# A change to a kernel

A Trainium2 kernel in raw Bass. Each change is traced through the code before it is run; then its result is given, and at the end why.

## The inputs

From the reference program:

~~~python
D_MODEL = 1024
BATCH = 1
SEQ = 256
DEPTH = 2
GRID_W = 64
CTX_LEN = 256
HEAD_DIM = 64
MIX_WIDTH = D_MODEL
RET_WIDTH = MIX_WIDTH // 4
SSD_WIDTH = MIX_WIDTH // 2
NA_WIDTH = MIX_WIDTH - RET_WIDTH - SSD_WIDTH
RET_HEADS = RET_WIDTH // HEAD_DIM
RET_DK = HEAD_DIM
SSD_HEADS = SSD_WIDTH // HEAD_DIM
SSD_HEADDIM = HEAD_DIM
SSD_GROUPS = 2
SSD_STATE = 64
SSD_CONV = 3
NA_HEADS = NA_WIDTH // HEAD_DIM
NA_WIN_ROWS = 8
NA_WIN_COLS = 16
NA_QBLOCK_COLS = 16
NA_KEY_COLS = NA_QBLOCK_COLS + NA_WIN_COLS
SCAN_CHUNK = 128
N_EXPERTS = 16
N_GROUPS = 4
EXPERTS_PER_GROUP = N_EXPERTS // N_GROUPS
TOP_K = 2
D_EXPERT = D_MODEL // 2
ROPE_BASE = 10000.0
EPS = 1e-6
IN_COLS = 4 * RET_WIDTH + 2 * SSD_WIDTH + 2 * SSD_GROUPS * SSD_STATE + 2 * SSD_HEADS + 3 * NA_WIDTH
SSD_XBC = SSD_WIDTH + 2 * SSD_GROUPS * SSD_STATE
SSD_XB = SSD_WIDTH + SSD_GROUPS * SSD_STATE
kernel_name = "hybrid_prefix_retention_ssd_natten_moe"
~~~

The reference program's inputs, by name, type and shape:

~~~text
x: float32 [1, 256, 1024]
c: float32 [1, 1024]
ctx: float32 [1, 256, 1024]
c_ctx: float32 [1024]
w_mod: float32 [2, 1024, 6144]
b_mod: float32 [2, 6144]
norm_mix: float32 [2, 1024]
norm_ffn: float32 [2, 1024]
w_in: float32 [2, 1024, 3088]
w_out: float32 [2, 1024, 1024]
ret_decay_f: float32 [2, 4]
ret_decay_b: float32 [2, 4]
ssd_conv_w: float32 [2, 3, 768]
ssd_conv_b: float32 [2, 768]
ssd_dt_bias_f: float32 [2, 8]
ssd_dt_bias_b: float32 [2, 8]
ssd_a_log_f: float32 [2, 8]
ssd_a_log_b: float32 [2, 8]
ssd_d: float32 [2, 8]
ssd_norm: float32 [2, 512]
na_q_norm: float32 [2, 64]
na_k_norm: float32 [2, 64]
na_rpb: float32 [2, 4, 15, 31]
router_w: float32 [1024, 16]
router_b: float32 [16]
w_gate: float32 [2, 16, 1024, 512]
w_up: float32 [2, 16, 1024, 512]
w_down: float32 [2, 16, 512, 1024]
~~~

## The kernel

This version passes the check below. Parts that the changes do not touch are left out, as marked.

~~~python
from contextlib import ExitStack
from dataclasses import dataclass
import math
import numpy as np
import concourse.bass as bass
from concourse import mybir
F32 = mybir.dt.float32
U32 = mybir.dt.uint32
I32 = mybir.dt.int32
ALU = mybir.AluOpType
ACT = mybir.ActivationFunctionType
AX = mybir.AxisListType
P = 128
D = 1024
KD = D // P
DEPTH = 2
GRID = 64
CTX = 256
SEQ = 256
TOK = CTX + SEQ
NT = TOK // P
HD = 64
RET_H, SSD_H, NA_H = 4, 8, 4
# ... lines 24 to 27 left out
EPS = 1e-6
# ... lines 29 to 38 left out
N_OUT = 2
SLOT = 4096
C_ID, C_LE, C_GT, C_GE, C_LT, C_ONE, C_DRET = (P * i for i in range(7))
# ... lines 42 to 52 left out
def shape_constants():
# ... lines 54 to 64 left out
    for n in range(2):
        t = np.arange(P) + n * P
        for axis, pos in enumerate((t // GRID, t % GRID)):
# ... lines 68 to 78 left out
def trunk(nc, ins, out):
    x, ctx_in = ins["x"], ins["ctx"]
    es = ExitStack()
    with es:
        sems = {}
        def S(name):
            if name not in sems:
                sems[name] = es.enter_context(nc.semaphore(name))
            return sems[name]
        def per_layer(name, l):
            T = len(tiles(l))
            jobs = in_jobs(l)
# ... lines 91 to 97 stand in the diff
                "vw_dve": 6, "st_pe": 6, "h_dve": 6, "mix_tr": KD, "mixT": KD,
                "diag0": len(segs(l)), "row0": len(segs(l)), "diag1": len(segs(l)), "row1": len(segs(l)),
                "ld_rowp": 16, "ld_bias": 16, "ld_nvw": 16, "nv_pe": NT, "nv_act": NT // 2,
            }
            table.update(dict.fromkeys(("sc_pe", "sl_dve", "mret_dve", "v_pool", "y_pe", "comb_dve", "dx_pool", "yz_dve",
                                        "yss_act", "gn_ms", "gn_rs", "na_out"), T))
            table.update(dict.fromkeys(("mf_dve", "mb_pool", "diag_pe"), 2 * T))
            table.update(dict.fromkeys(("s_pe", "mx_dve", "p_act", "pt_pe", "pt_dve", "pv_pe"), NA_H * T))
            table.update({"turn_pe": KD, "turn_act": KD, "f_stored": 16, "chosen_dve": 1, "pos_pe": 1, "rounds_dve": 1, "order_dve": 1})
# ... lines 107 to 113 stand in the diff
        def sb(name, *shape):
            return es.enter_context(nc.sbuf_tensor(name, [P, *shape], F32))
        h = sb("h", NT, D)
        featT = sb("featT", KD, TOK)
        tokA = sb("tokA", NT, D)
        ring = sb("ring", 2, SLOT)
        const = sb("const", N_CONST)
        colp = sb("colp", DEPTH, N_COLP)
        condT = sb("condT", KD, 2)
        silT = sb("silT", KD, 32)
        mod = sb("mod", DEPTH, 48, 2)
        modA = sb("modA", DEPTH, 2, KD, 2)
        rw = sb("rw", KD + 1, NE)
        rb = sb("rb", NE)
        stat = sb("stat", 24)
        stat2 = sb("stat2", 24)
# ... lines 130 to 132 left out
        rounds = es.enter_context(nc.sbuf_tensor("rounds", [P, 2 * DEPTH], I32))
# ... lines 134 to 170 left out
        xpad = carve(6, 2, CTX + 2)
# ... lines 172 to 187 left out
        diag = carve(2, D)
        grow = carve(2, D)
# ... lines 190 to 195 left out
        bias = carve(NA_H, 6, GRID)
# ... lines 197 to 211 left out
        rows = tokA.rearrange("p t d -> p (t d)")
        buffers = [slots[2], slots[3], ring[:, 1, :], slots[4], slots[5], ring[:, 0, :], featT.rearrange("p k c -> p (k c)"), rows]
# ... lines 214 to 218 left out
        Xg = carve(1, D)
# ... lines 220 to 255 left out
        ps = es.enter_context(nc.psum_tensor("ps", [P, 8, 512], F32))
        ident = const[:, C_ID:C_ID + P]
# ... lines 258 to 287 left out
        def tiles(l):
            return list(range(NT)) if l < DEPTH - 1 else [2, 3]
        def in_jobs(l):
            jobs = [("bc_dt", "f", 4, "A"), ("bc_dt", "f", 5, "A"), ("bc_dt", "dt", 0, "A")]
            jobs += [("x", "f", 0, "A"), ("fold", "fold", 0, "D")]
            jobs += [("x", "f", f, "A") for f in range(1, 4)]
            jobs += [("ret_qk", "t", t, "D") for t in range(NT)]
            jobs += [("na_qk", "t", t, "D") for t in range(NT)]
# ... lines 296 to 301 left out
        def cols_needed(l, piece, t):
            full = l < DEPTH - 1 or t >= 2
# ... lines 304 to 311 left out
        def segs(l):
            return [0, 1] if l < DEPTH - 1 else [1]
        def dve_jobs_done(l, name, i):
            jobs = in_jobs(l)
            n = next(n for n, q in enumerate(jobs) if q[0] == name and q[2] == i and q[3] == "D")
# ... lines 317 to 319 left out
        for l in range(DEPTH):
            STREAMS.append([(l, n) for n in range(N_FIRST, N_MOD)]
                           + [(l + 1, n) for n in range(N_FIRST) if l + 1 < DEPTH])
# ... lines 323 to 330 left out
        def mod_copy(l, u):
            if l > 0 and u < mods_in_scan(l):
                return tokA[:, u % 4, 768:768 + mod_width(l)]
            at = 512 * (u % 4)
            return featT.rearrange("p k c -> p (k c)")[:, at:at + mod_width(l)]
# ... lines 336 to 350 left out
        def static_pieces():
            p = []
            for l in range(DEPTH):
                if l == 0:
                    p += [("mod", *q) for q in STREAMS[0]]
                p += [("in", l, n) for n in range(N_IN)]
                p += [("mod", *q) for q in STREAMS[l + 1]]
                p += [("out", l, n) for n in range(N_OUT)]
# ... lines 359 to 362 left out
        def stream_of(piece):
            return next(n for n, q in enumerate(STREAMS) if piece[1:] in q)
# ... lines 365 to 367 left out
        def use_of(piece):
            kind, l, n = piece
            if kind == "mod":
                st = stream_of(piece)
                return "mod_pe", st, (STREAMS[st].index((l, n)) + 1) * 512 // mod_width(st)
            if kind == "in":
                return "in_pe", l, 1 + max(i for i, j in enumerate(in_jobs(l)) if j[0] == IN_PIECES[n][0])
            return "out_pe", l, N_OUT * (len(tiles(l)) - 1) + n + 1
        def before(piece):
            ps_ = static_pieces()
            same = [q for q in ps_[:ps_.index(piece)] if slot_of(q) == slot_of(piece)]
# ... lines 379 to 384 stand in the diff
            T = len(tiles(l))
            return (first * (2 * NT // 4) + n_round * (2 * T // 4) + (q // 4 + 1)) * 16
        def ended(l, first, n_round, n):
            return first * NT + n_round * len(tiles(l)) + n
# ... lines 389 to 391 left out
        class Plan:
# ... lines 393 to 411 left out
            def unit_of(self, q):
                return next(u for u, qs in enumerate(self.units()) if q in qs)
# ... lines 414 to 425 left out
        PLANS = [Plan(*TIERS[l], ORDERS[l], (NE - 2, NE - 1) if l == DEPTH - 1 else ()) for l in range(DEPTH)]
        assert all(p.small(NE - 1) for p in PLANS)
        for q in PLANS[DEPTH - 1].joined:
            assert PLANS[DEPTH - 1].small(q) and PLANS[DEPTH - 1].ranks[q] == q
# ... lines 430 to 459 left out
        rows_in = [nc.dram_tensor(f"ffn_rows{l}", (P * len(tiles(l)), D), F32, kind="Internal").ap() for l in range(DEPTH)]
        rows_out = [nc.dram_tensor(f"expert_rows{l}", (PLANS[l].no_row() + 1, D), F32, kind="Internal").ap() for l in range(DEPTH)]
        block = es.enter_context(nc.Block())
        @block.sync
        def _(sp):
            sp.dma_start(const[:, :], ins["consts"]).then_inc(S("ld_const"), 16)
            sp.dma_start(condT[:, :, :], ins["condT"]).then_inc(S("ld_cond"), 16)
            for l in range(DEPTH):
# ... lines 468 to 481 left out
            def layer_rows(l):
                rp = ins["rowp"]
                sp.dma_start(rowp, bass.AP(rp.tensor, l * N_ROWP, [[0, P], [1, N_ROWP]])).then_inc(S("ld_rowp"), 16)
                sp.dma_start(bias.rearrange("p a b c -> p (a b c)"), ins["bias"][l]).then_inc(S("ld_bias"), 16)
            for l in range(DEPTH):
                nt = len(tiles(l))
                mine = [q for q in static_pieces() if l == (max(stream_of(q) - 1, 0) if q[0] == "mod" else q[1])]
                if l > 0:
                    sp.wait_ge(S("up_pe"), (first + R) * NE)
                for m, piece in enumerate(mine):
# ... lines 492 to 500 left out
                    if piece == ("mod", *STREAMS[l + 1][3]):
# ... lines 502 to 516 left out
                for n in range(N_OUT):
# ... lines 518 to 526 left out
                more = sp.value_load(rounds[0:1, DEPTH + l:DEPTH + l + 1], min_val=0, max_val=2 * nt)
# ... lines 528 to 561 left out
            sp.wait_ge(S("no_row"), 16 * DEPTH)
            for t in range(2):
                sp.wait_ge(S("h_end"), summed(DEPTH - 1, first, R, 1 - t))
# ... lines 565 to 567 left out
        def _(pe):
            mm = nc.tensor.matmul
            tr = nc.tensor.transpose
# ... lines 571 to 580 left out
            def mod_unit(l, u):
                n, c = divmod(u * mod_width(l), 512)
                q = ("mod", *STREAMS[l][n])
# ... lines 584 to 599 left out
            def modulation(l):
                pe.wait_ge(S("sil"), 1)
                for u in range(mod_units(l)):
                    mod_unit(l, u)
                    if u == 1:
# ... lines 605 to 617 stand in the diff
            def project(l):
                jobs = in_jobs(l)
                pe.wait_ge(S("a_evac"), upto("a_evac", l, KD // 2))
                pe.wait_ge(S("a_evac_dve"), upto("a_evac_dve", l, KD // 2))
                for n, (name, kind, i, _) in enumerate(jobs):
# ... lines 623 to 634 left out
                    if kind == "f":
                        c = P * (i % 4)
                        lo = 0 if (l < DEPTH - 1 or i != 5) else CTX
                        for k in range(KD):
                            o = mm(bank[:, lo:TOK], W[:, k, c:c + P], featT[:, k, lo:TOK],
                                   start=k == 0, stop=k == KD - 1)
                    elif kind == "dt":
                        for k in range(KD):
                            g = 32 * (k % 4)
                            o = mm(bank[g:g + 32, :], W[:, k, 240:272], featT[:, k, :], start=k < 4, stop=k >= 4)
# ... lines 645 to 648 left out
                    else:
                        lo, hi = cols_needed(l, name, i)
                        for k in range(KD):
                            o = mm(bank[:, lo:hi], featT[:, k, P * i:P * i + P], W[:, k, lo:hi],
# ... lines 653 to 660 left out
            def turn_scan_operands(l):
                pe.wait_ge(S("in_dve"), upto("in_dve", l, dve_jobs_done(l, "ret_qk", NT - 1)))
                for n, f in enumerate((4, 0, 1, 2, 3)):
# ... lines 664 to 667 left out
                    for t in range(NT):
                        i = tr(ps[:, 4 + n % 2, P * t:P * t + P], src[:, P * t:P * t + P], ident)
                    i.then_inc(S("x_tr"), 1)
                for t in range(NT):
# ... lines 672 to 675 left out
                    for b in range(0 if full else 2, 4):
                        i = tr(ps[:, 6 + t % 2, P * b:P * b + P], qk[:, t, P * b:P * b + P], ident)
                    i.then_inc(S("ret_tr"), 1)
            def turn_na_operands(l):
# ... lines 680 to 682 left out
                for t in range(NT):
# ... lines 684 to 687 left out
                    for b in range(0 if full else 2, 4):
                        i = tr(ps[:, 6 + t % 2, P * b:P * b + P], nqk[:, t, P * b:P * b + P], ident)
                    i.then_inc(S("naT_tr"), 1)
            def decay_sums(l):
# ... lines 692 to 694 left out
                for n, (tri, a) in enumerate(((LE, f), (GE, b), (GT, f), (LT, b))):
                    mm(ps[:, 4, 48 * n:48 * n + 48], tri, a, start=True, stop=True)
                mm(ps[:, 4, 192:288], ONE, Aall[:, :, :], start=True, stop=True).then_inc(S("cum_pe"), 1)
            def states(l):
                pe.wait_ge(S("x_evac"), upto("x_evac", l, 5))
                pe.wait_ge(S("ret_evac"), upto("ret_evac", l, NT))
                for n, (d, t) in enumerate(STATE_STEPS):
# ... lines 702 to 717 left out
            def scan_tile(l, n, t):
# ... lines 719 to 743 left out
                for d in dirs_of(t):
# ... lines 745 to 750 left out
                    for r in range(RET_H):
                        s = slice(64 * (r % 2), 64 * (r % 2) + 64)
# ... lines 753 to 774 left out
            def scan(l):
# ... lines 776 to 782 left out
                for n, t in enumerate(tiles(l)):
                    scan_tile(l, n, t)
            def na_values(l, ts):
                pe.wait_ge(S("ld_nvw"), upto("ld_nvw", l, 16))
                for t in ts:
                    for k in range(KD):
                        i = mm(ps[:, 6 + t // 2, 256 * (t % 2):256 * (t % 2) + 256], featT[:, k, P * t:P * t + P], nvw[:, k, :],
                               start=k == 0, stop=k == KD - 1)
                    i.then_inc(S("nv_pe"), 1)
            def attention(l):
                un = att_units(l)
                pe.wait_ge(S("comb_dve"), upto("comb_dve", l, len(tiles(l))))
                def scores(n):
                    t, hd = un[n]
                    s = slice(64 * (hd % 2), 64 * (hd % 2) + 64)
                    keys = TOK if t >= 2 else CTX
# ... lines 799 to 803 left out
                    if lat:
                        j = 2 - 2 * (t - 2)
                        pe.wait_ge(S("ld_bias"), upto("ld_bias", l, 16))
                        i = mm(ps[:, n % 2, CTX:TOK], ident, bias[:, hd, j:j + 4, :], start=False, stop=True)
                    i.then_inc(S("s_pe"), 1)
                def turn(n):
# ... lines 810 to 814 left out
                    for b in range(nk):
                        i = tr(ps[:, 2 + n % 2, P * b:P * b + P], Pm[:, n % 2, P * b:P * b + P], ident)
# ... lines 817 to 844 left out
            def output(l):
                ts = tiles(l)
                pe.wait_ge(S("na_out"), upto("na_out", l, len(ts)))
                for k in range(KD):
                    if k >= 2:
                        pe.wait_ge(S("mixT"), upto("mixT", l, k - 1))
                    for t in ts:
                        i = tr(ps[:, 6 + k % 2, P * t:P * t + P], tokA[:, t, P * k:P * k + P], ident)
                    i.then_inc(S("mix_tr"), 1)
                gate_rows(l, 0)
                pe.wait_ge(S("mixT"), upto("mixT", l, KD))
                pe.wait_ge(S("mod_evac"), upto("mod_evac", l + 1, 1))
                n = 0
                for half in range(N_OUT):
# ... lines 859 to 864 stand in the diff
                            pe.wait_ge(S("res_dve"), upto("res_dve", l, n - 1))
                        for k in range(KD):
                            i = mm(ps[:, 4 + n % 2, :], featT[:, k, P * t:P * t + P], piece(p)[:, k, :],
# ... lines 868 to 877 stand in the diff
                               start=True, stop=True)
# ... lines 879 to 886 stand in the diff
                for k in range(KD):
                    g = 32 * (k % 4)
                    i = mm(ps[g:g + 32, 0, P * ts[0]:TOK], rw[:, k:k + 2, :], featT[:, k, P * ts[0]:TOK],
                           start=k < 4, stop=k >= 4)
# ... lines 891 to 896 left out
            def turn_back(l):
                for k in range(KD):
# ... lines 899 to 902 left out
                    for t in tiles(l):
                        i = tr(ps[:, 4 + k % 4, P * t:P * t + P], featT[:, k, P * t:P * t + P], ident)
# ... lines 905 to 911 left out
            def experts(l):
# ... lines 913 to 922 left out
                def turn_x(r, u):
# ... lines 924 to 926 left out
                    for k in range(KD):
                        o = tr(ps[:, 5 + k // 4, P * (k % 4):P * (k % 4) + P], gathered[u % 2][:, P * k:P * k + P], ident)
# ... lines 929 to 955 left out
                def turn_h(r, q):
# ... lines 957 to 959 left out
                    for b in range(plan.columns(q) // P):
                        o = tr(ps[:, 2, P * b:P * b + P], hp[:, P * b:P * b + P], ident)
# ... lines 962 to 986 left out
                def turn_slots(r):
                    pe.wait_ge(S("row_steps"), r.all * 23 + (n_round * 4 + 26))
                    pe.wait_ge(S("who_dve"), r.heads + (len(units) + 1))
                    for j in range(2):
                        for i in range(T):
                            c = P * (T * j + i)
                            o = tr(ps[:, 7, c:c + P], slot_gate[:, j, i, :], ident)
                    o.then_inc(S("join_pe"), 1)
                def join(r, q):
# ... lines 996 to 998 left out
                    for i in range(T):
                        for half in range(2):
                            s = slice(64 * half, 64 * half + 64)
# ... lines 1002 to 1005 left out
                pe.wait_ge(S("row1"), upto("row1", l, len(segs(l))))
# ... lines 1007 to 1037 left out
            for l in range(DEPTH):
                norm_transpose(l, "a", range(NT), range(4 if l == 0 else 0, KD))
                project(l)
                scan(l)
                na_values(l, range(NT - 1))
# ... lines 1043 to 1049 stand in the diff
                experts(l)
        @block.scalar
        def _(act):
            A = nc.scalar.activation
# ... lines 1054 to 1062 left out
            def mod_rows(l, units):
                for u in units:
                    act.wait_ge(S("mod_pe"), upto("mod_pe", l, u + 1))
                    A(mod_copy(l, u), mod_row(l, u), ACT.Identity).then_inc(S("mod_row"), 1)
            def square_rows(l, which, ts):
                for t in ts:
# ... lines 1069 to 1082 stand in the diff
                    i.then_inc(S(which + "_evac"), 1)
            def project(l):
                jobs = in_jobs(l)
                act.wait_ge(S("pad_zero"), upto("pad_zero", l, 1))
                for n, (name, kind, i, eng) in enumerate(jobs):
# ... lines 1088 to 1099 left out
                    if kind == "f":
                        if l < DEPTH - 1 or i != 5:
                            A(xpad[:, i, :, 1:CTX + 1], heads(bank, 2), ACT.Identity).then_inc(S("in_act"), 1)
                        else:
                            A(xpad[:, i, 1, 1:CTX + 1], bank[:, CTX:TOK], ACT.Identity).then_inc(S("in_act"), 1)
                    elif kind == "dt":
                        A(dtT, bank, ACT.Identity).then_inc(S("in_act"), 1)
                    elif name == "ret_vg":
                        o = A(ret(XV[:, i, :], HD).rearrange("p g (j c) -> p j g c", j=2),
                              bank[:, 0:256].rearrange("p (j g c) -> p j g c", j=2, g=2), ACT.Identity)
                        if i in tiles(l):
                            o = A(tokA[:, i, 0:256], bank[:, 256:512], ACT.Silu)
                        o.then_inc(S("in_act"), 1)
                    else:
                        A(tokA[:, i, 256:768], bank, ACT.Silu).then_inc(S("in_act"), 1)
                    if (name, i) == ("z", tiles(l)[len(tiles(l)) // 2 - 1]):
                        turn_na_operands(l)
            def convolved(l):
                for n, f in enumerate((4, 5, 0, 1, 2, 3)):
                    act.wait_ge(S("conv_dve"), upto("conv_dve", l, n + 1))
                    dst = xT[:, f, :] if f < 4 else BCT[:, f - 4, :]
                    if f == 5 and l == DEPTH - 1:
                        dst = dst[:, CTX:TOK]
# ... lines 1123 to 1130 left out
            def turn_scan_operands(l):
                for n, f in enumerate((4, 0, 1, 2, 3)):
# ... lines 1133 to 1136 left out
                    A(dst, src, ACT.Identity).then_inc(S("x_evac"), 1)
                for t in range(NT):
                    lo = 0 if t in tiles(l) else 2
                    act.wait_ge(S("ret_tr"), upto("ret_tr", l, t + 1))
                    A(retT[:, lo:4, P * t:P * t + P], heads(ps[:, 6 + t % 2, :], 4)[:, lo:4, :],
                      ACT.Identity).then_inc(S("ret_evac"), 1)
            def turn_na_operands(l):
                for t in range(NT):
                    lo = 0 if t in tiles(l) else 2
                    act.wait_ge(S("naT_tr"), upto("naT_tr", l, t + 1))
                    A(naT[:, lo:4, P * t:P * t + P], heads(ps[:, 6 + t % 2, :], 4)[:, lo:4, :],
                      ACT.Identity).then_inc(S("naT_evac"), 1)
            def softplus(l):
# ... lines 1150 to 1152 left out
                link(A(dta[:, :, :], dta[:, :, :], ACT.Exp, scale=-1.0))
                A(dta[:, :, :], dta[:, :, :], ACT.Ln, bias=1.0).then_inc(S("dt_ln"), 1)
            def scan(l):
# ... lines 1156 to 1169 left out
                for n in range(len(ts)):
# ... lines 1171 to 1173 left out
                    A(heads(sq, 2), ssd(line(y2), HD), ACT.Square,
                      accum_out=stat[:, 8 + n:9 + n]).then_inc(S("yss_act"), 1)
# ... lines 1176 to 1178 left out
            def na_values(l):
                for b in range(NT // 2):
                    act.wait_ge(S("nv_pe"), upto("nv_pe", l, 2 * b + 2))
                    A(nav[:, 2 * b:2 * b + 2, :], heads(ps[:, 6 + b, :], 2), ACT.Identity).then_inc(S("nv_act"), 1)
            def attention(l):
                for n, (t, hd) in enumerate(att_units(l)):
                    keys = TOK if t >= 2 else CTX
# ... lines 1186 to 1188 left out
                    A(Pm[:, n % 2, 0:keys], ps[:, n % 2, 0:keys], ACT.Exp, bias=nmx[:, n:n + 1],
                      accum_out=nsum[:, n:n + 1]).then_inc(S("p_act"), 1)
                    mod_rows(l + 1, mod_at(l + 1, "unit", n))
            def mixT(l):
                ts = tiles(l)
                lo, hi = P * ts[0], P * ts[-1] + P
                for k in range(KD):
                    act.wait_ge(S("mix_tr"), upto("mix_tr", l, k + 1))
                    A(featT[:, k, lo:hi], ps[:, 6 + k % 2, lo:hi], ACT.Identity).then_inc(S("mixT"), 1)
            def gate_rows(l, which):
                act.wait_ge(S(f"row{which}_pe"), upto(f"row{which}_pe", l, 1))
                for seg in segs(l):
                    A(grow[:, seg, :], flat(2 * seg, 1024), ACT.Identity).then_inc(S(f"row{which}"), 1)
            def affinities(l):
# ... lines 1203 to 1205 left out
                A(affT[:, P * ts[0]:TOK], ps[:, 0, P * ts[0]:TOK], ACT.Identity).then_inc(S("rt_act"), 1)
            def sigmoids(l):
                ts = tiles(l)
                act.wait_ge(S("rt_tr"), upto("rt_tr", l, 1))
# ... lines 1210 to 1216 stand in the diff
                    A(tokA[:, ts[0]:NT, P * k:P * k + P], heads(ps[:, 4 + k % 4, :], NT)[:, ts[0]:NT, :],
                      ACT.Identity).then_inc(S("turn_act"), 1)
                act.wait_ge(S("turn_act"), upto("turn_act", l, KD))
                act.dma_start(rows_in[l].rearrange("(t p) d -> p t d", p=P), tokA[:, ts[0]:NT, :]
                              ).then_inc(S("f_stored"), 16)
            def experts(l):
# ... lines 1223 to 1228 left out
                def turned_x(r, u):
# ... lines 1230 to 1232 left out
                    A(XT[:, u % 2, :, :], heads(flat(5, 1024), KD), ACT.Identity).then_inc(S("xT_act"), 1)
# ... lines 1234 to 1239 left out
                def turned_h(r, q):
# ... lines 1241 to 1245 left out
                    A(H_[:, 0:n, :], heads(ps[:, 2, 0:P * n], n), ACT.Identity).then_inc(S("hT_act"), 1)
# ... lines 1247 to 1259 left out
                with act.Fori(0, R) as n_round:
# ... lines 1261 to 1263 left out
                    for q in range(NE):
# ... lines 1265 to 1274 left out
                        if plan.joined and q == NE - 4:
                            act.wait_ge(S("join_pe"), n_round * 3 + 1)
                            A(slot_rows.rearrange("p j t s -> p (j t s)"), ps[:, 7, :], ACT.Identity).then_inc(S("slots_act"), 1)
                    if not plan.joined:
                        store(r, NE - 1)
                    for i in range(0 if plan.joined else T):
                        t = t0 + i
                        act.wait_ge(S(f"back{2 * i % 4}"), backs(l, 2 * i, first, n_round))
                        A(tokA[:, t, :], back[2 * i % 4], ACT.Identity, scale=gate2[:, 1, t:t + 1]).then_inc(S("half_act"), 1)
            for l in range(DEPTH):
                if l == 0:
                    act.wait_ge(S("ld_h"), 32)
                square_rows(l, "a", range(NT))
                if l == 0:
                    mod_rows(0, range(mod_units(0)))
                norm_evac(l, "a", range(NT))
                project(l)
                scan(l)
                na_values(l)
# ... lines 1294 to 1300 stand in the diff
                turn_back(l)
                experts(l)
        @block.vector
        def _(dve):
# ... lines 1305 to 1313 left out
            def modulation(l):
                dve.wait_ge(S("ld_colp"), 16 * DEPTH)
                dve.wait_ge(S("mod_turned"), upto("mod_turned", l, 1))
                parts = []
                for m in sorted({m for m, _ in STREAMS[l]}):
                    mine = [n for n, q in enumerate(STREAMS[l]) if q[0] == m]
# ... lines 1320 to 1322 left out
                for m, lo, hi, at in parts:
                    i = V.tensor_tensor(mod[:, m, lo:hi, :], cols[:, at:at + hi - lo, :],
                                        spread(colp[:, m, L_BMOD + lo:L_BMOD + hi], 2), ALU.add)
                after(i, "mod_evac", l, 1)
                for m, lo, hi, at in parts:
                    for which, c in ((0, L_NMIX), (1, L_NFFN)):
                        b = 24 * which + 8
                        if lo <= b < hi:
                            i = V.scalar_tensor_tensor(modA[:, m, which, :, :], mod[:, m, b:b + 8, :], 1.0,
                                                       spread(colp[:, m, c:c + 8], 2), ALU.add, ALU.mult)
                i.then_inc(S("modA"), 1)
            def norm_rows(l, which, ts):
                n = len(ts)
                for m, group in enumerate(norm_groups(ts)):
                    a = slice(group[0], group[-1] + 1)
                    dve.wait_ge(S(which + "_sq"), upto(which + "_sq", l, n if m else n - 1))
                    V.tensor_scalar(stat2[:, a], stat[:, a], 1.0 / D, EPS, ALU.mult, ALU.add
                                    ).then_inc(S(which + "_ms"), 1)
                for m, group in enumerate(norm_groups(ts)):
                    dve.wait_ge(S(which + "_rs"), upto(which + "_rs", l, m + 1))
                    for t in group:
                        V.tensor_scalar(tokA[:, t, :], h[:, t, :], stat2[:, t:t + 1], None, ALU.mult
                                        ).then_inc(S(which + "_hn"), 1)
            def norm_evac(l, which):
# ... lines 1347 to 1354 stand in the diff
                    i.then_inc(S(which + "_evac_dve"), 1)
            def project(l):
                jobs = in_jobs(l)
                for n, (name, kind, i, eng) in enumerate(jobs):
                    if eng != "D":
# ... lines 1360 to 1379 left out
            def convolve(l):
                for n, f in enumerate((4, 5, 0, 1, 2, 3)):
                    dve.wait_ge(S("in_act"), upto("in_act", l, n + 1 + (n >= 2)))
                    full = l < DEPTH - 1 or f != 5
                    dst = heads(xT[:, f, :] if f < 4 else BCT[:, f - 4, :], 2)
                    sg = slice(0, 2) if full else slice(1, 2)
                    w = [colp[:, l, L_CW + 3 * f + j:L_CW + 3 * f + j + 1] for j in range(3)]
                    src = [xpad[:, f, sg, j:j + CTX] for j in range(3)]
# ... lines 1388 to 1392 left out
            def na_squares(l):
# ... lines 1394 to 1400 left out
                V.tensor_scalar(rs[:, :, 4:8], rs[:, :, 4:8], 1.0 / HD, EPS, ALU.mult, ALU.add)
                V.tensor_scalar(rs[:, ts[0]:NT, 0:4], rs[:, ts[0]:NT, 0:4], 1.0, HD * EPS, ALU.mult, ALU.add
# ... lines 1403 to 1445 left out
            def states(l):
# ... lines 1447 to 1453 left out
                for n, (d, t) in enumerate(STATE_STEPS):
# ... lines 1455 to 1491 left out
            def scan_sum(l, n):
# ... lines 1493 to 1496 left out
                for k, d in enumerate(ds):
# ... lines 1498 to 1503 left out
            def scan_tail(l, n):
# ... lines 1505 to 1508 left out
                V.tensor_tensor(y2s, ys, heads(tokA[:, t, 256:768], 2), ALU.mult).then_inc(S("yz_dve"), 1)
                four = lambda v: v.rearrange("p g (h c) -> p g h c", h=2)
                yr, sqr = four(ret(line(y), HD)), four(ret(line(y2), HD))
                mu, var = heads(stat2[:, 8:12], 2), heads(stat2[:, 16:20], 2)
# ... lines 1513 to 1517 left out
                V.tensor_scalar(var, var, 1.0 / HD, EPS, ALU.mult, ALU.add)
                dve.wait_ge(S("yss_act"), upto("yss_act", l, n + 1))
                V.tensor_scalar(stat2[:, 20:21], stat[:, 8 + n:9 + n], 1.0 / (SSD_H * HD), EPS, ALU.mult, ALU.add
                                ).then_inc(S("gn_ms"), 1)
            def scan_gate(l, n):
# ... lines 1523 to 1526 left out
                var = heads(stat2[:, 16:20], 2)
                dve.wait_ge(S("gn_rs"), upto("gn_rs", l, n + 1))
                V.scalar_tensor_tensor(heads(tokA[:, t, 256:768], 2), y2s, stat2[:, 20:21],
                                       heads(rowp[:, R_NORM:R_NORM + 512], 2), ALU.mult, ALU.mult)
                link(V.tensor_tensor(yr, yr, spread2(var, HD), ALU.mult))
                g = tokA[:, t, 0:256].rearrange("p (j g c) -> p g j c", j=2, g=2)
# ... lines 1533 to 1544 left out
            def attention(l):
                un = att_units(l)
                def maximum(n):
                    keys = TOK if un[n][0] >= 2 else CTX
# ... lines 1549 to 1558 left out
                def normalise(tile):
                    t = tiles(l)[tile]
                    c = slice(NA_H * tile, NA_H * tile + NA_H)
                    dve.wait_ge(S("pv_pe"), upto("pv_pe", l, NA_H * (tile + 1)))
                    link(V.reciprocal(nrec[:, c], nsum[:, c]))
                    o = V.tensor_tensor(heads(tokA[:, t, 768:1024], NA_H), heads(ps[:, 4 + 2 * (tile % 2), 0:256], NA_H),
# ... lines 1565 to 1575 left out
            def gate_diag(l, which):
                for seg in segs(l):
                    c = 24 * which + 16
                    V.tensor_tensor(heads(diag[:, seg, :], KD), repeat(ident, KD),
                                    spread(mod[:, l, c:c + 8, seg], P), ALU.mult).then_inc(S(f"diag{which}"), 1)
            def residual(l):
                dve.wait_ge(S("row0"), upto("row0", l, len(segs(l))))
# ... lines 1583 to 1585 left out
                for t in ts:
                    for half in range(N_OUT):
                        c = slice(512 * half, 512 * half + 512)
                        dve.wait_ge(S("out_pe"), upto("out_pe", l, n + 1))
# ... lines 1590 to 1595 stand in the diff
                t0 = ts[0]
                dve.wait_ge(S("ld_rb"), 16)
                V.memset(key[:, 0:1], 2.0 ** 20)
                V.memset(key[:, 1:2], 2.0 ** 19)
# ... lines 1600 to 1665 left out
            def assign(l):
# ... lines 1667 to 1700 left out
                V.tensor_scalar(rounds[:, DEPTH + l:DEPTH + l + 1], few[:, 1:2], -1.0, None, ALU.add).then_inc(S("rounds_dve"), 1)
# ... lines 1702 to 1709 left out
            def experts(l):
# ... lines 1711 to 1804 left out
                def add_rows(n_round):
                    for i in range(T):
# ... lines 1807 to 1809 left out
                        V.scalar_tensor_tensor(tokA[:, t, :], back[q % 4], gate2[:, 0, t:t + 1], tokA[:, t, :], ALU.mult, ALU.add
                                               ).then_inc(S("both_dve"), 1)
                        dve.wait_ge(S("both_dve"), ended(l, first, n_round, i + 1))
                        V.tensor_tensor(tokA[:, t, :], tokA[:, t, :], grow[:, t // 2, :], ALU.mult).then_inc(S("gated_dve"), 1)
                        dve.wait_ge(S("gated_dve"), ended(l, first, n_round, i + 1))
                        V.tensor_tensor(h[:, t, :], h[:, t, :], tokA[:, t, :], ALU.add).then_inc(S("h_end"), 1)
                dve.wait_ge(S("row1"), upto("row1", l, len(segs(l))))
# ... lines 1817 to 1854 left out
            for l in range(DEPTH):
                norm_rows(l, "a", range(NT))
# ... lines 1857 to 1859 left out
                project(l)
                na_scale(l)
                scan(l)
                attention(l)
# ... lines 1864 to 1870 stand in the diff
                experts(l)
        @block.gpsimd
        def _(pool):
            G = nc.gpsimd
# ... lines 1875 to 1881 left out
            def rope(l):
                for n, t in enumerate((2, 3)):
# ... lines 1884 to 1890 left out
                    for half in range(2):
                        o, s = slice(16 * half, 16 * half + 16), slice(16 - 16 * half, 32 - 16 * half)
# ... lines 1893 to 1933 left out
            def scan_tail(l, n):
                pool.wait_ge(S("gn_ms"), upto("gn_ms", l, n + 1))
                rsqrt(stat2[:, 16:21], 5).then_inc(S("gn_rs"), 1)
# ... lines 1937 to 1984 left out
            for l in range(DEPTH):
# ... lines 1986 to 1989 left out
                for c in (0, CTX + 1):
                    i = G.memset(xpad[:, :, :, c:c + 1], 0.0)
                i.then_inc(S("pad_zero"), 1)
                for m, group in enumerate(norm_groups(range(NT))):
                    pool.wait_ge(S("a_ms"), upto("a_ms", l, m + 1))
                    rsqrt(stat2[:, group[0]:group[-1] + 1], len(group)).then_inc(S("a_rs"), 1)
# ... lines 1996 to 2004 left out
                scan_head(l, 0)
                for n in range(len(ts)):
                    skip_part(l, n)
                    if n + 1 < len(ts):
# ... lines 2009 to 2015 stand in the diff
_RAW = ["x", "ctx", "router_w", "router_b"]
def _lines(w):
    return np.ascontiguousarray(np.swapaxes(w.reshape(*w.shape[:-2], -1, P, w.shape[-1]), -3, -2)
                                ).reshape(*w.shape[:-2], P, -1)
def _bias(rpb):
# ... lines 2021 to 2024 left out
    out = np.zeros((DEPTH, 2, GRID, NA_H, 6, GRID), np.float32)
# ... lines 2026 to 2028 left out
    return out.reshape(DEPTH, P, -1)
def _layout(i):
# ... lines 2031 to 2035 left out
    for k, n in (("w_mod", N_MOD), ("w_out", N_OUT)):
        w = np.asarray(i[k])
        a[k] = _lines(np.swapaxes(w.reshape(DEPTH, D, n, 512), 1, 2))
    w_in = np.asarray(i["w_in"])
    for n, (_, c, w) in enumerate(IN_PIECES):
        a[f"w_in{n}"] = _lines(w_in[:, :, c:c + w])
    a["bias"] = _bias(np.asarray(i["na_rpb"]))
# ... lines 2043 to 2047 left out
    cw = cw.reshape(DEPTH, 3, 6, P).transpose(0, 3, 2, 1).reshape(DEPTH, P, 18)
# ... lines 2049 to 2052 left out
    qn = np.broadcast_to(g("na_q_norm")[:, None], (DEPTH, NA_H, HD)).reshape(DEPTH, -1)
    kn = np.broadcast_to(g("na_k_norm")[:, None], (DEPTH, NA_H, HD)).reshape(DEPTH, -1)
# ... lines 2055 to 2060 left out
def kernel(**inputs):
# ... lines 2062 to 2067 left out
    out = nc.dram_tensor("out_0", (SEQ, D), F32, kind="ExternalOutput").ap()
    trunk(nc, ins, out)
    r = _run(nc, [arrays], core_ids=[0])
    return r.results[0]["out_0"].reshape(1, SEQ, D)
~~~

## The check

Each version is built for the chip and then run in the instruction-level simulator with its race detector on. The run must end, and the outputs must be finite and agree with the reference within bounds. A version can fail by a data race, a semaphore race, a deadlock, NaN or inf, wrong values, a read of memory that it has not written, or a refusal by the build. The simulator fills memory that was never written with NaN and refuses most reads of bytes that still belong to an earlier tile.

## Change 1, to the kernel above

~~~diff
--- before.py
+++ after.py
@@ -91,7 +91,7 @@
             a, d = emptied(jobs, len(jobs))
             table = {
                 "mod_pe": mod_units(l), "mod_row": mod_units(l), "in_pe": len(jobs), "in_act": a, "in_dve": d, "out_pe": N_OUT * T, "res_dve": N_OUT * T,
-                "a_sq": NT, "a_hn": NT, "a_tr": KD, "a_evac": KD // 2, "a_evac_dve": KD // 2, "f_sq": T, "f_hn": T, "f_tr": KD, "f_evac": KD // 2, "f_evac_dve": KD // 2,
+                "a_sq": NT, "a_hn": NT, "a_tr": KD, "a_evac": KD // 2, "a_evac_dve": KD // 2, "f_sq": T, "f_hn": T, "f_tr": KD + f_turned(l) // 2, "f_evac": (KD + f_turned(l)) // 2, "f_evac_dve": (KD + f_turned(l)) // 2, "f_ms": len(f_groups(l)), "f_rs": len(f_groups(l)),
                 "conv_dve": 6, "conv_act": 6, "x_tr": 5, "x_evac": 5, "ret_tr": NT, "ret_evac": NT, "rope": 2,
                 "na_sq": NT, "na_ss": NT, "na_norm": NT, "naT_tr": NT, "naT_evac": NT,
                 "rf_dve": T + 1, "rb_pool": T + 1, "seg_pe": T + 1, "e_act": T + 1,
@@ -107,7 +107,7 @@
             table.update(dict.fromkeys(("mod_turned", "mod_evac", "modA", "pad_zero", "na_ms", "na_rs",
                                         "dt_abs", "dt_ln", "nA_act", "loga", "cum_pe", "ex_act", "row0_pe",
                                         "row1_pe", "rt_pe", "rt_act", "rt_tr", "rt_sig"), 1))
-            table.update(dict.fromkeys(("a_ms", "a_rs", "f_ms", "f_rs"), 2))
+            table.update(dict.fromkeys(("a_ms", "a_rs"), 2))
             return table[name]
         def upto(name, l, n):
             return n + sum(per_layer(name, m) for m in range(l))
@@ -379,6 +379,10 @@
             return same[-1] if same else None
         def joined_sum(i):
             return flat(5 * i, 1024)
+        def f_groups(l):
+            return [[0, 1], [2], [3]] if l < DEPTH - 1 else [[2], [3]]
+        def f_turned(l):
+            return KD if l < DEPTH - 1 else 0
         def norm_groups(ts):
             return [list(ts)[:-1], list(ts)[-1:]]
         def backs(l, q, first, n_round):
@@ -605,13 +609,14 @@
                         norm_transpose(l, "a", range(NT), range(4))
                 mod_end(l)
             def norm_transpose(l, which, ts, blocks=range(KD)):
-                pe.wait_ge(S(which + "_hn"), upto(which + "_hn", l, len(ts)))
+                pe.wait_ge(S(which + "_hn"), upto(which + "_hn", l, len(ts) if which == "a" else len(tiles(l))))
                 if which == "f":
                     pe.wait_ge(S("row1"), upto("row1", l, len(segs(l))))
                 for k in blocks:
                     if k >= 4:
                         name = which + ("_evac" if k % 2 == 0 else "_evac_dve")
-                        pe.wait_ge(S(name), upto(name, l, (k - 4) // 2 + 1))
+                        ahead = f_turned(l) // 2 if which == "f" else 0
+                        pe.wait_ge(S(name), upto(name, l, ahead + (k - 4) // 2 + 1))
                     for j, t in enumerate(ts):
                         i = tr(ps[:, 1 + k % 4, P * t:P * t + P], tokA[:, t, P * k:P * k + P], ident)
                     i.then_inc(S(which + "_tr"), 1)
@@ -859,6 +864,8 @@
                     p = ("out", l, half)
                     pe.wait_ge(S(f"piece{slot_of(p)}"), landed(p))
                 for t in ts:
+                    if f_turned(l) and t == ts[-1]:
+                        context_turned(l)
                     for half in range(N_OUT):
                         p = ("out", l, half)
                         if n >= 2:
@@ -868,10 +875,22 @@
                                    start=k == 0, stop=k == KD - 1)
                         i.then_inc(S("out_pe"), 1)
                         n += 1
+            def context_turned(l):
+                pe.wait_ge(S("row0"), upto("row0", l, len(segs(l))))
+                pe.wait_ge(S("f_hn"), upto("f_hn", l, 2))
+                for k in range(KD):
+                    for t in range(2):
+                        c = 256 * (k % 2) + P * t
+                        i = tr(ps[:, k // 2, c:c + P], tokA[:, t, P * k:P * k + P], ident)
+                    if k % 2 == 1:
+                        i.then_inc(S("f_tr"), 1)
             def gate_rows(l, which):
                 pe.wait_ge(S(f"diag{which}"), upto(f"diag{which}", l, len(segs(l))))
                 if which == 1:
                     pe.wait_ge(S("row0"), upto("row0", l, len(segs(l))))
+                    if f_turned(l):
+                        pe.wait_ge(S("f_evac"), upto("f_evac", l, f_turned(l) // 2))
+                        pe.wait_ge(S("f_evac_dve"), upto("f_evac_dve", l, f_turned(l) // 2))
                 for seg in segs(l):
                     for hf in range(2):
                         i = mm(ps[:, 2 * seg + hf, :], ONE, diag[:, seg, 512 * hf:512 * hf + 512],
@@ -879,8 +898,8 @@
                 i.then_inc(S(f"row{which}_pe"), 1)
             def router(l):
                 ts = tiles(l)
-                pe.wait_ge(S("f_evac"), upto("f_evac", l, KD // 2))
-                pe.wait_ge(S("f_evac_dve"), upto("f_evac_dve", l, KD // 2))
+                pe.wait_ge(S("f_evac"), upto("f_evac", l, (KD + f_turned(l)) // 2))
+                pe.wait_ge(S("f_evac_dve"), upto("f_evac_dve", l, (KD + f_turned(l)) // 2))
                 pe.wait_ge(S("ld_rw"), 16)
                 pe.wait_ge(S("zeroed"), 2)
                 pe.wait_ge(S("row1"), upto("row1", l, len(segs(l))))
@@ -1043,7 +1062,7 @@
                 attention(l)
                 output(l)
                 gate_rows(l, 1)
-                norm_transpose(l, "f", tiles(l))
+                norm_transpose(l, "f", [2, 3])
                 router(l)
                 turn_back(l)
                 places(l)
@@ -1069,14 +1088,20 @@
                     if which == "a" and l > 0:
                         act.wait_ge(S("h_end"), summed(l - 1, *rounds_run[l - 1], NT - 1 - t))
                     elif which == "f":
-                        act.wait_ge(S("res_dve"), upto("res_dve", l, N_OUT * (t - ts[0] + 1)))
+                        act.wait_ge(S("res_dve"), upto("res_dve", l, N_OUT * (t - tiles(l)[0] + 1)))
                     A(tokA[:, t, :], h[:, t, :], ACT.Square, accum_out=stat[:, t:t + 1]).then_inc(S(which + "_sq"), 1)
+            def context_evac(l):
+                act.wait_ge(S("modA"), upto("modA", l + 1, 1))
+                for k in (0, 1, 4, 5):
+                    act.wait_ge(S("f_tr"), upto("f_tr", l, k // 2 + 1))
+                    A(featT[:, k, 0:CTX], ps[:, k // 2, 256 * (k % 2):256 * (k % 2) + CTX], ACT.Identity,
+                      scale=modA[:, l, 1, k, 0:1], bias=mod[:, l, 24 + k, 0:1]).then_inc(S("f_evac"), 1)
             def norm_evac(l, which, ts):
                 m = 0 if which == "a" else 1
                 act.wait_ge(S("modA"), upto("modA", l + m, 1))
                 for k in range(0, KD, 2):
-                    act.wait_ge(S(which + "_tr"), upto(which + "_tr", l, k + 1))
-                    for seg in (segs(l) if which == 'f' else [0, 1]):
+                    act.wait_ge(S(which + "_tr"), upto(which + "_tr", l, (f_turned(l) // 2 if which == "f" else 0) + k + 1))
+                    for seg in ([1] if which == "f" else [0, 1]):
                         c = slice(CTX * seg, CTX * seg + CTX)
                         i = A(featT[:, k, c], ps[:, 1 + k % 4, c], ACT.Identity,
                               scale=modA[:, l, m, k, seg:seg + 1], bias=mod[:, l, 24 * m + k, seg:seg + 1])
@@ -1210,7 +1235,7 @@
                 A(aff[:, ts[0]:NT, :], heads(ps[:, 1, NE * ts[0]:NE * NT], len(ts)), ACT.Sigmoid).then_inc(S("rt_sig"), 1)
             def turn_back(l):
                 ts = tiles(l)
-                act.wait_ge(S("f_tr"), upto("f_tr", l, KD))
+                act.wait_ge(S("f_tr"), upto("f_tr", l, KD + f_turned(l) // 2))
                 sigmoids(l)
                 for k in range(KD):
                     act.wait_ge(S("turn_pe"), upto("turn_pe", l, k + 1))
@@ -1294,7 +1319,10 @@
                 attention(l)
                 mixT(l)
                 gate_rows(l, 0)
-                square_rows(l, "f", tiles(l))
+                square_rows(l, "f", tiles(l)[:-1])
+                if f_turned(l):
+                    context_evac(l)
+                square_rows(l, "f", tiles(l)[-1:])
                 gate_rows(l, 1)
                 norm_evac(l, "f", tiles(l))
                 affinities(l)
@@ -1347,8 +1375,8 @@
                 m = 0 if which == "a" else 1
                 dve.wait_ge(S("modA"), upto("modA", l + m, 1))
                 for k in range(1, KD, 2):
-                    dve.wait_ge(S(which + "_tr"), upto(which + "_tr", l, k + 1))
-                    for seg in (segs(l) if which == "f" else [0, 1]):
+                    dve.wait_ge(S(which + "_tr"), upto(which + "_tr", l, (f_turned(l) // 2 if which == "f" else 0) + k + 1))
+                    for seg in ([1] if which == "f" else [0, 1]):
                         c = slice(CTX * seg, CTX * seg + CTX)
                         i = V.tensor_scalar(featT[:, k, c], ps[:, 1 + k % 4, c], modA[:, l, m, k, seg:seg + 1],
                                             mod[:, l, 24 * m + k, seg:seg + 1], ALU.mult, ALU.add)
@@ -1590,6 +1618,24 @@
                         link(V.tensor_tensor(Pm[:, n % 2, :], grow[:, t // 2, c], ps[:, 4 + n % 2, :], ALU.mult))
                         V.tensor_tensor(h[:, t, c], h[:, t, c], Pm[:, n % 2, :], ALU.add).then_inc(S("res_dve"), 1)
                         n += 1
+                    for m, group in enumerate(f_groups(l)):
+                        if group[-1] == t:
+                            norm_group(l, m, group)
+                    if f_turned(l) and t == ts[-2]:
+                        context_evac(l)
+            def norm_group(l, m, group):
+                a = slice(group[0], group[-1] + 1)
+                dve.wait_ge(S("f_sq"), upto("f_sq", l, group[-1] - tiles(l)[0] + 1))
+                V.tensor_scalar(stat2[:, a], stat[:, a], 1.0 / D, EPS, ALU.mult, ALU.add).then_inc(S("f_ms"), 1)
+                dve.wait_ge(S("f_rs"), upto("f_rs", l, m + 1))
+                for t in group:
+                    V.tensor_scalar(tokA[:, t, :], h[:, t, :], stat2[:, t:t + 1], None, ALU.mult).then_inc(S("f_hn"), 1)
+            def context_evac(l):
+                dve.wait_ge(S("modA"), upto("modA", l + 1, 1))
+                for k in (2, 3, 6, 7):
+                    dve.wait_ge(S("f_tr"), upto("f_tr", l, k // 2 + 1))
+                    V.tensor_scalar(featT[:, k, 0:CTX], ps[:, k // 2, 256 * (k % 2):256 * (k % 2) + CTX],
+                                    modA[:, l, 1, k, 0:1], mod[:, l, 24 + k, 0:1], ALU.mult, ALU.add).then_inc(S("f_evac_dve"), 1)
             def route(l):
                 ts = tiles(l)
                 T = len(ts)
@@ -1864,7 +1910,6 @@
                 modulation(l + 1)
                 gate_diag(l, 0)
                 residual(l)
-                norm_rows(l, "f", tiles(l))
                 norm_evac(l, "f")
                 route(l)
                 assign(l)
@@ -2009,7 +2054,7 @@
                         scan_head(l, n + 1)
                     else:
                         scan_tail(l, n)
-                for m, group in enumerate(norm_groups(ts)):
+                for m, group in enumerate(f_groups(l)):
                     pool.wait_ge(S("f_ms"), upto("f_ms", l, m + 1))
                     rsqrt(stat2[:, group[0]:group[-1] + 1], len(group)).then_inc(S("f_rs"), 1)
                 first, R = experts(l, R if l else 0)
~~~

### Trace

1. The hunks in order.
- Table: `f_tr` becomes 8+4 in layer 0 and 8 in layer 1. `f_evac` and `f_evac_dve` become 8 and 4. `f_ms` and `f_rs` become 3 and 2.
- The old entry of 2 keeps only `a_ms`, `a_rs`.
- Helpers `f_groups` and `f_turned` (8, 0).
- PE `norm_transpose`: new `f_hn` target, and evacuation waits offset by `ahead`.
- PE `output`: calls `context_turned` before tile 3.
- New `context_turned`, banks 0-3; `gate_rows(1)` gets evacuation waits.
- `router` waits raised; PE main now transposes only [2, 3].
- ACT: `square_rows` base, new `context_evac`, `norm_evac` offset and seg 1 only.
- ACT `turn_back` target raised; main splits the squares around `context_evac`.
- DVE `norm_evac` likewise; `residual` now runs `norm_group` and `context_evac`; the later `norm_rows` "f" goes.
- Pool iterates `f_groups`.

2. Totals per layer. In layer 0 `context_turned` increments `f_tr` at k = 1, 3, 5, 7, four times, and `norm_transpose` adds eight: 12. ACT `context_evac` has four increments and `norm_evac` four: 8; DVE likewise. Pool and DVE each make three `f_rs` and `f_ms` increments. Layer 1 gives 8, 4, 4, 2. These equal the table, so layer 1 bases (12, 8, 3) match. The `a` groups still make two each.

3. Is h finished when it is normalised? DVE completion must not be taken from queue order. Group [0, 1] waits `f_sq` 2; ACT's second square waited `res_dve` 4, which the last h add of tile 1 increments. Group [2] waits 3, behind `res_dve` 6; group [3] waits 4, behind 8. In layer 1, group [2] waits 2-2+1 = 1 beyond the base and ACT used 2*(2-2+1) = 2. The chain DVE, ACT, DVE orders each read.

4. Statistics: `V.tensor_scalar(stat2[:, a], stat[:, a], ...)` increments `f_ms`; Pool waits m+1, runs `rsqrt` with length 2, 1, 1, and increments `f_rs`; DVE waits m+1 before using `stat2[:, t:t+1]`. Columns 0-3 are disjoint from the scan's 8-20. The body of `rsqrt` is left out; a length of 1 was already used for the last group.

5. tokA: may tile 0 be overwritten while mix data is still needed? ACT's `mixT` waited for every `mix_tr` before any square, so the transposes had read all of tokA. DVE's write of tile t comes after `f_sq` for that tile, hence after ACT's throwaway square output. PE reads tiles 0 and 1 after `f_hn` 2, and only those two had been written by then.

6. PSUM banks 0-3 in `context_turned`. The previous content is the gate row for `row0`; `pe.wait_ge(S("row0"), upto("row0", l, len(segs(l))))` waits for both ACT copies. Output matmuls use banks 4 and 5. For k = 0 the target is bank 0, columns 0-255; k = 1 gives bank 0, 256-511; k = 4 gives bank 2, 0-255; k = 7 gives bank 3, 256-511. Could an engine read a bank PE is still filling? The increment comes at odd k, after both halves. ACT's k = 0, 1 wait 1 and k = 4, 5 wait 3; DVE's k = 2, 3 wait 2 and k = 6, 7 wait 4. ACT holds banks 0, 2 and DVE banks 1, 3, so the two never share a bank. The Trainium skill's PSUM page says collisions go by bank and quadrant, which this split respects. Transposes do not accumulate here, and cleared bits leave the first half's data.

7. Next writer of banks 0-3 is `gate_rows(l, 1)`. It waits `f_evac` and `f_evac_dve` at 4 each, exactly all context evacuations. Then `norm_transpose` in banks 1-4 waits `row1` and all four `f_hn`; the last implies the bank 4 residual reads are over.

8. featT columns 0-255 are overwritten while output is in progress. The readers are output matmuls for tiles 0 and 1, before `context_turned` in PE order. The Trainium skill's TensorE page says matmuls start and complete in program order, so `f_tr` implies those reads ended. Tile 3 reads columns 384-511 and tile 2 reads 256-383, outside the write. ACT's earlier `mixT` write precedes DVE's write through PE's `mixT` wait. Scale and bias are `modA[:, l, 1, k, 0:1]` and `mod[:, l, 24 + k, 0:1]`, segment 0, what the old loop used; both wait `modA` for l+1, and DVE's `modulation(l + 1)` runs before `residual`.

9. Deadlock, layer 0. PE finishes tiles 0, 1 and goes on to tile 2: n = 4 waits `res_dve` 3, n = 5 waits 4. DVE makes these before `norm_group` 0. That group needs ACT squares 0 and 1 and Pool only. DVE then does tile 2 (`out_pe` 6), and its group needs square 2, which ACT performs before `context_evac`. PE meanwhile waits only `row0` and `f_hn` 2, then delivers `f_tr` 4. Both evacuations proceed; DVE takes tile 3, with PE n = 6 waiting `res_dve` 5 and n = 7 waiting 6. ACT squares tile 3 after `res_dve` 8, and group [3] completes. No edge returns to a later instruction.

10. Does `gate_rows(1)` find its diagonal? The lines at the start of `residual` are left out, but the printed main order has no other place for `gate_diag(l, 1)` between the neighbours, and the diff does not touch it. ACT overwrites `grow` only after square 3, so after `res_dve` 8 and all DVE reads of it.

11. The shortened transpose. With `ahead` = 4, k = 4 waits `f_evac` 5, the first `norm_evac` block, which freed bank 1. k = 5 waits `f_evac_dve` 5 for bank 2; k = 7 waits 6 for bank 4. ACT's `norm_evac` k = 0 waits `f_tr` 5, the first new transpose; k = 6 waits 11. DVE's k = 7 waits 12. Segment 1 covers columns 256-511, the columns of tiles 2 and 3. With `ahead` = 0 in layer 1 the old values return.

12. Downstream. `router` waits 8 and 8, so all featT columns are written, the context half included. ACT `turn_back` waits `f_tr` 12 before it overwrites tokA. Left-out lines that might wait on the old `f_tr` or `f_evac` numbers cannot be checked. New operands are SBUF or PSUM on ACT and DVE in fp32, with one PSUM tensor input each; Pool touches only SBUF.

13. Weighing. No fault appears in the printed lines. The riskiest new access is the reuse of banks 0-3 and featT columns 0-255 during the output projection; the `row0` and `f_tr` waits, and the four-count waits in `gate_rows`, close it. What remains is a stale count in a line not printed. The forecast is that the version passes.

Verdict before the run: it passes the check (chance of passing: 88 in 100).

### Result

The version passed the check. It also gave the right result on a Trainium2 chip.

## Why change 1 passed

A near version failed with a data race:

~~~text
PsumBankConflict: PSUM bank conflict (core 0): Activation READ(ps) and the earlier PE WRITE(ps) both use PSUM bank 0, partitions 0-31, and nothing orders them: the earlier instruction is PE instruction #1011 and engine Activation is only synchronized with PE instructions through #1009.
Prior Instruction I-2789 :  PE Matmult out=[dt.float32@ps_set+384:[[4096, 128], [1, 128]]] in=[dt.float32@const_set:[[1332, 128], [1, 128]], dt.float32@tokA_set+1152:[[4096, 128], [1, 128]]] start_tensor_calc=True stop_tensor_calc=True is_transpose=True tile_size=(128, 128) tile_position=(0, 0)  update:S[f_tr]++1
[cut]
~~~

From that version to this one (the hunks that bear on the fault; 4 others are left out):

~~~diff
--- before.py
+++ after.py
@@ -883,5 +883,6 @@
                         c = 256 * (k % 2) + P * t
                         i = tr(ps[:, k // 2, c:c + P], tokA[:, t, P * k:P * k + P], ident)
-                    i.then_inc(S("f_tr"), 1)
+                    if k % 2 == 1:
+                        i.then_inc(S("f_tr"), 1)
             def gate_rows(l, which):
                 pe.wait_ge(S(f"diag{which}"), upto(f"diag{which}", l, len(segs(l))))
@@ -1092,6 +1093,6 @@
             def context_evac(l):
                 act.wait_ge(S("modA"), upto("modA", l + 1, 1))
-                for k in range(0, KD, 2):
-                    act.wait_ge(S("f_tr"), upto("f_tr", l, k + 1))
+                for k in (0, 1, 4, 5):
+                    act.wait_ge(S("f_tr"), upto("f_tr", l, k // 2 + 1))
                     A(featT[:, k, 0:CTX], ps[:, k // 2, 256 * (k % 2):256 * (k % 2) + CTX], ACT.Identity,
                       scale=modA[:, l, 1, k, 0:1], bias=mod[:, l, 24 + k, 0:1]).then_inc(S("f_evac"), 1)
@@ -1632,6 +1633,6 @@
             def context_evac(l):
                 dve.wait_ge(S("modA"), upto("modA", l + 1, 1))
-                for k in range(1, KD, 2):
-                    dve.wait_ge(S("f_tr"), upto("f_tr", l, k + 1))
+                for k in (2, 3, 6, 7):
+                    dve.wait_ge(S("f_tr"), upto("f_tr", l, k // 2 + 1))
                     V.tensor_scalar(featT[:, k, 0:CTX], ps[:, k // 2, 256 * (k % 2):256 * (k % 2) + CTX],
                                     modA[:, l, 1, k, 0:1], mod[:, l, 24 + k, 0:1], ALU.mult, ALU.add).then_inc(S("f_evac_dve"), 1)
~~~

The most fragile place is bank 0 of `ps` inside `context_turned`, where two block rows share one bank. PE transposes k = 0 into columns 0-255 and k = 1 into columns 256-511. `if k % 2 == 1:` raises `f_tr` only after both, so ACT's wait `upto("f_tr", l, k // 2 + 1)` for k = 0 covers the whole bank.

The near version incremented at every k, and ACT waited `k + 1`, which is 1 for k = 0. ACT could then read bank 0 while PE was still writing k = 1. The message shows this: its PE write is at `ps_set+384` from `tokA_set+1152`, which is k = 1, t = 1 (256 + 128; 1024 + 128). It is #1011, while ACT was synchronised only through #1009.

The columns were disjoint, but the deciding rule goes by bank and quadrant. The message states it for bank 0, partitions 0-31, and the Trainium skill's PSUM page says the same for the chip.

The near version also let ACT take k = 0 and DVE k = 1 from one bank with no order between them. The lists `(0, 1, 4, 5)` and `(2, 3, 6, 7)` remove that by giving ACT banks 0 and 2 and DVE banks 1 and 3. That second conflict alone was not run.

The trace in hindsight. Step 6 decided it: the increment after both halves, and the split of banks between ACT and DVE.

Step 5 is false in "only those two had been written by then". PE reaches `context_turned` after issuing tile 2's output matmuls, so before or during its transposes ACT's square and DVE's normalised row may already be written to tile 2 of tokA. This is harmless, since those transposes read tiles 0 and 1.

Steps 4, 10 and 12 lean on left-out lines: the body of `rsqrt`, the place of the second diagonal, and possible stale waits. The passing simulator and chip runs settle that none of these breaks the tested run.

To carry over. When two transposes are packed into halves of one PSUM bank and another engine evacuates them, check that the wait covers the last PE write into the whole bank, and that two evacuating engines do not share that bank unordered.
